# A change to a kernel

A Trainium2 kernel in raw Bass. Each change is traced through the code before it is run; then its result is given, and at the end why.

## The inputs

From the reference program:

~~~python
D_MODEL = 2048
BATCH = 1
SEQ = 256
DEPTH = 2
N_MEM = 256
MEM_HEADS = 4
MEM_HEAD_DIM = 128
MEM_WIDTH = MEM_HEADS * MEM_HEAD_DIM
MIX_WIDTH = D_MODEL
TOKEN_WIDTH = MIX_WIDTH - MEM_WIDTH
POOL_GROUPS = 4
POOL_WINDOWS = (2, 4, 8, 16)
POOL_GROUP_DIM = TOKEN_WIDTH // POOL_GROUPS
MLA_HEADS = 12
QK_NOPE_DIM = 128
QK_ROPE_DIM = 64
V_HEAD_DIM = 128
Q_LORA_RANK = 512
KV_LORA_RANK = 512
ROPE_THETA = 10000.0
Q_BLOCK = 128
MLA_SCALE = (QK_NOPE_DIM + QK_ROPE_DIM) ** -0.5
MLA_IN_WIDTH = Q_LORA_RANK + KV_LORA_RANK + QK_ROPE_DIM + MEM_WIDTH
MLA_OUT_WIDTH = MLA_HEADS * V_HEAD_DIM + MEM_WIDTH
D_FF = 5632
CONV_WIDTH = 3
N_POOL_LAYERS = (DEPTH + 1) // 2
N_MLA_LAYERS = DEPTH // 2
ALPHA = (2 * DEPTH) ** 0.25
BETA = (8 * DEPTH) ** -0.25
LN_EPS = 1e-5
RMS_EPS = 1e-6
kernel_name = "hybrid_pool_mla_memory_encoder"
~~~

The reference program's inputs, by name, type and shape:

~~~text
x: float32 [1, 256, 2048]
mem: float32 [1, 256, 2048]
positions: int32 [1, 256]
pool_w_in: float32 [1, 2048, 2048]
pool_group_w: float32 [1, 4, 384, 384]
pool_scale: float32 [1, 1536]
pool_w_out: float32 [1, 2048, 2048]
mla_w_in: float32 [1, 2048, 1600]
mla_q_norm_g: float32 [1, 512]
mla_kv_norm_g: float32 [1, 512]
mla_w_uq: float32 [1, 512, 2304]
mla_w_uk: float32 [1, 512, 1536]
mla_w_uv: float32 [1, 512, 1536]
mla_w_out: float32 [1, 2048, 2048]
mem_w_kv: float32 [2, 2048, 1024]
ln1_g: float32 [2, 2048]
ln1_b: float32 [2, 2048]
ln2_g: float32 [2, 2048]
ln2_b: float32 [2, 2048]
ffn_w_up: float32 [2, 2048, 11264]
ffn_conv_w: float32 [2, 3, 11264]
ffn_conv_b: float32 [2, 11264]
ffn_w_down: float32 [2, 5632, 2048]
~~~

## The kernel

This version passes the check below. Parts that the changes do not touch are left out, as marked.

~~~python
from contextlib import ExitStack
import concourse.bass as bass
from concourse import mybir
P = 128
F32 = mybir.dt.float32
F32R = mybir.dt.float32r
I32 = mybir.dt.int32
ALU = mybir.AluOpType
ACT = mybir.ActivationFunctionType
AX_X = mybir.AxisListType.X
RING = 4
UNIT = 1024
BANK = 512
HEAD = 128
ROPE = 64
WINDOWS = (2, 4, 8, 16)
PAD = 8
MAGIC = 1.5 * 2.0 ** 23
TWO_PI_PARTS = (6.28125, 1.9350051879882812e-03, 3.0199159819e-07)
class Steps:
    def __init__(self, engine, sem):
        self.engine, self.sem, self.n, self.turn = engine, sem, 0, 0
    def done(self, instruction):
        instruction.then_inc(self.sem, 1)
        self.n += 1
        return self.n
    def wait(self, n=None):
        self.engine.wait_ge(self.sem, (self.n if n is None else n) + self.turn)
    def loop(self, i, per_turn):
        self.first, self.per_turn = self.n, per_turn
        self.turn = i * per_turn
    def end_loop(self, turns):
        assert self.n - self.first == self.per_turn, (self.n - self.first, self.per_turn)
        self.turn = 0
        self.n = self.first + self.per_turn * turns
def encoder_trunk(nc, x, mem, positions, pool_w_in, pool_group_w, pool_scale, pool_w_out, mla_w_in,
                  mla_q_norm_g, mla_kv_norm_g, mla_w_uq, mla_w_uk, mla_w_uv, mla_w_out, mem_w_kv,
                  ln1_g, ln1_b, ln2_g, ln2_b, ffn_w_up, ffn_conv_w, ffn_conv_b, ffn_w_down, inv_freq, out):
    _, S, D = x.shape
    DEPTH = ffn_w_up.shape[0]
    FF = ffn_w_down.shape[1]
    KC = D // P
    FC = FF // P
    TB = S // P
    MEM_HEADS = mem_w_kv.shape[2] // (2 * HEAD)
    MLA_HEADS = mla_w_uk.shape[2] // HEAD
    QL = mla_w_uq.shape[1]
    LC = QL // P
    POOL_CH = D - MEM_HEADS * HEAD
    POOL_CHUNKS = POOL_CH // P
    GC = POOL_CHUNKS // len(WINDOWS)
    ALPHA = (2 * DEPTH) ** 0.25
    MEM_SCALE = HEAD ** -0.5
    MLA_SCALE = (HEAD + ROPE) ** -0.5
    assert (S, D, DEPTH, FC, MEM_HEADS, MLA_HEADS, LC) == (256, 2048, 2, 44, 4, 12, 4)
    UG = KC // 2
    DG = FC // 2
    FG = FC // 4
    U_IN0 = 2 * UG
    U_K = [0, U_IN0 + 4 * UG]
    U_GW = U_K[1] + UG
    U_OUT = [U_GW + 6, 0]
    U_V = [UG, U_OUT[0] + 4 * UG]
    U_UP = [U_V[1] + UG, 0]
    U_DOWN = [U_UP[0] + 2 * FG * UG, 0]
    U_IN1 = U_DOWN[0] + 4 * DG
    U_UQ = U_IN1 + 3 * UG + 2
    U_QR = U_UQ + 6
    U_UK = U_QR + 3
    U_UV = U_UK + 6
# ... lines 71 to 73 left out
    U_END = U_DOWN[1] + 4 * DG
    G_IN0, G_GW, G_OUT0 = 2, 7, 10
    G_K, G_V = [0, 6], [1, G_OUT0 + 4]
# ... lines 77 to 79 left out
    G_UQ = G_IN1 + 4
    G_QR = G_UQ + 3
    G_UK = G_QR + 2
    G_UV = G_UK + 3
    G_OUT1 = G_UV + 3
    G_OUT = [G_OUT0, G_OUT1]
    G_UP = [G_UP0, G_OUT1 + 4]
    G_DOWN = [G_DOWN0, G_OUT1 + 4 + 2 * FG]
    H_K, H_IN0 = [0, 5], 1
    H_GW = H_K[1] + 1
    H_OUT = [H_GW + 3, 0]
    H_UP = [H_OUT[0] + 3, 0]
    H_DOWN = [H_UP[0] + 2 * FG, 0]
    H_IN1 = H_DOWN[0] + 3
    H_UQ = H_IN1 + 4
    H_QR = H_UQ + 3
    H_UK = H_QR + 2
# ... lines 97 to 99 left out
    kv_scratch = nc.dram_tensor("kv_scratch", (P, 8 * S), F32, kind="Internal").ap()
    with ExitStack() as ctx:
        def sb(name, shape, dt=F32):
            return ctx.enter_context(nc.sbuf_tensor(name, shape, dt))
        def sem(name):
            return ctx.enter_context(nc.semaphore(name))
# ... lines 106 to 108 left out
        res = sb("res", [P, KC, S])
        KB = 1024
# ... lines 111 to 114 left out
        XY = base0
        AR = XY + KC * 2 * S * 4
        TR = AR + FC * 2 * S * 4
        assert nc.sbuf_base == TR + 3088 * 4, (nc.sbuf_base, TR)
        def at(name, shape, offset, dt=F32):
            return nc.alloc_sbuf_tensor_at(name, shape, dt, offset=offset)
        xy = at("xy", [P, KC, 2 * S], XY, F32R)
        act_hl = at("act_hl", [P, FC, 2 * S], AR, F32R)
        first_half = [at(f"first_half{k}", [P, 4, S], o) for k, o in ((0, AR + 32 * KB), (1, XY), (2, AR), (3, XY))]
# ... lines 124 to 137 left out
        u_pad = at("u_pad", [P, POOL_CHUNKS, S + 2 * PAD], AR + 32 * KB)
        win = [at(f"win{k}", [P, GC, S + 2 * PAD], TR + KB + 3264 * k) for k in range(2)]
        y_pool = [at(f"y_pool{k}", [P, 4, S], AR + (32 + 4 * k) * KB) for k in range(2)]
        pooled = at("pooled", [P, POOL_CHUNKS, 2 * S], AR + 65 * KB, F32R)
        qn_hl = at("qn_hl", [P, LC, 2 * S], AR, F32R)
        kvn_hl = at("kvn_hl", [P, LC, 2 * S], AR + 8 * KB, F32R)
        latent = at("latent", [P, LC, S], AR + 16 * KB)
        latent_sq = at("latent_sq", [P, LC, S], AR + 20 * KB)
        k_rope = at("k_rope", [P, 1, S], AR + 24 * KB)
        k_swap = at("k_swap", [P, 1, S], AR + 25 * KB)
        q_rope = at("q_rope", [P, MLA_HEADS // 2, S], AR + 26 * KB)
        q_swap = at("q_swap", [P, MLA_HEADS // 2, S], AR + 32 * KB)
        q_nope = at("q_nope", [P, MLA_HEADS, S], AR + 38 * KB)
        k_nope = at("k_nope", [P, MLA_HEADS, S], AR + 50 * KB)
        v_mla = at("v_mla", [P, TB, MLA_HEADS * HEAD], AR + 62 * KB)
        kv_back = at("kv_back", [P, 2, 4 * S], AR + 78 * KB)
        out_rows = at("out_rows", [P, TB, D], AR)
        h_pad = at("h_pad", [P, 4, S + 2], TR)
        gate = at("gate", [P, 4, S], TR + 4128)
        val = at("val", [P, 4, S], TR + 4128 + 4 * KB)
        probs = [at(f"probs{k}", [P, TB, S], TR + KB + 2 * KB * k) for k in range(3)]
        probs_t = [at(f"probs_t{k}", [P, TB, S], TR + 7 * KB + 2 * KB * k) for k in range(2)]
        soft = at("soft", [P, 4, 2 * 16], TR + 11 * KB)
        shift, mean, var, std, rstd, mean_rstd, fold_a = [at(n, [P, S], TR + KB * k) for k, n in enumerate(
            ["shift", "mean", "var", "std", "rstd", "mean_rstd", "fold_a"])]
        fold_b = at("fold_b", [P, 2, S], TR + 7 * KB)
        conv_col = sb("conv_col", [P, DEPTH, 4, 2 * FC])
        ln_col = sb("ln_col", [P, 4, DEPTH, KC])
        misc_col = sb("misc_col", [P, POOL_CHUNKS + 2 * LC])
        ident = sb("ident", [P, P])
        ones = sb("ones", [P, P])
        cos_t = sb("cos_t", [P, 1, S])
        sin_t = sb("sin_t", [P, 1, S])
        sign = sb("sign", [P, 1])
        freq = sb("freq", [P, 1])
        eps = sb("eps", [P, 1])
        inv_count = sb("inv_count", [P, len(WINDOWS), S])
        sqrt_warm = sb("sqrt_warm", [P, 1])
        silu_warm = sb("silu_warm", [P, 1])
        ps = ctx.enter_context(nc.psum_tensor("ps", [P, 8, BANK], F32))
        raw_landed = [sem(f"raw_landed{s}") for s in range(RING)]
        hi_ready = sem("hi_ready")
        lo_ready = sem("lo_ready")
# ... lines 181 to 192 left out
        x_hi = sem("x_hi")
        x_ready = sem("x_ready")
# ... lines 195 to 223 left out
        var_ready = sem("var_ready")
        std_ready = sem("std_ready")
        normed = sem("normed")
        affine = sem("affine")
# ... lines 228 to 251 left out
        def bank_set(g):
            return (g % 2) * 4
        def first_cols(g, nb=4):
            return ps[:, bank_set(g):bank_set(g) + nb, 0:S]
        def second_cols(g, nb=4):
            return ps[:, bank_set(g):bank_set(g) + nb, S:2 * S]
        def stat_banks(k):
            b = bank_set(LN_AT[k][4]) + 2
            return b, b + 1
        def head_bank(l, kind, n):
            n = {"scores": n % 3, "turned": 3 + n % 3, "out": 6 + n % 2}[kind]
            return (n + 4 * (1 - l)) % 8
        def wide(t, n):
            return t.to_broadcast([P, n, S])
        LN_AT = [(0, 0, U_OUT[0], UG, G_OUT[0], H_OUT[0]), (0, 1, U_DOWN[0], DG, G_DOWN[0], H_DOWN[0]),
                 (1, 0, U_OUT[1], UG, G_OUT[1], H_OUT[1]), (1, 1, U_DOWN[1], DG, G_DOWN[1], H_DOWN[1])]
        OUT_TURN = POOL_CHUNKS // 2
        PIECES = [(c, 1) for c in range(4)] + [(c, 2) for c in range(4, KC, 2)]
        NP = len(PIECES)
        U_NEXT = [U_V[1], U_IN1, U_UP[1], U_END]
        def pieces_in(j):
            return sum(c <= 2 * j + 1 for c, _ in PIECES)
        def splits_after(k, p):
            if k == 0:
                return min(U_NEXT[0] + RING + 2 + p, U_UP[0] + RING + 2)
            return U_NEXT[k] + min(PIECES[p][0] // 2, RING + 2 if k != 1 else KC)
        HEADS = [[("mem", h) for h in range(MEM_HEADS)],
                 [("mem", h) for h in range(MEM_HEADS)] + [("mla", h) for h in range(MLA_HEADS)]]
        HEAD0 = [0, MEM_HEADS]
        def y_chunk(l, n):
            kind, h = HEADS[l][n]
            return POOL_CHUNKS + h if kind == "mem" else h
        def n_loads(u):
            if U_QR <= u < U_QR + 3:
                return LC
            return 2 if U_GW <= u < U_GW + 6 or U_IN1 + 2 * UG <= u < U_IN1 + 2 * UG + 2 or U_UQ <= u < U_QR else 1
        def landed(u):
            return 16 * sum(n_loads(v) for v in range(u % RING, u + 1, RING))
        @block.sync
        def _(sp):
            def load(u, src, turn=0):
                s = u % RING
                if u >= RING:
                    sp.wait_ge(lo_ready, u - RING + 1 + turn)
                sp.dma_start(raw[:, s, :].rearrange("p (a b) -> p a b", a=2), src).then_inc(raw_landed[s], 16)
            def load_parts(u, parts):
                s = u % RING
                assert len(parts) == n_loads(u)
                sp.wait_ge(lo_ready, u - RING + 1)
                for cols, n, src in parts:
                    if cols is None:
                        dst = raw[:, s, :].rearrange("p (c w) -> p c w", c=8)[:, :, n * ROPE:(n + 1) * ROPE]
                    else:
                        dst = raw[:, s, cols].rearrange("p (a b) -> p a b", a=n)
                    sp.dma_start(dst, src).then_inc(raw_landed[s], 16)
            def rows(w):
                return w.rearrange("(c p) n -> p c n", p=P)
            def load_groups(u0, w, cols, n_units, first=0):
                for g, c in enumerate(cols):
                    for j in range(n_units):
                        r = 2 * ((j + first) % n_units)
                        load(u0 + g * n_units + j, rows(w)[:, r:r + 2, c:c + 512])
            def load_group_loop(u0, w, n_groups, n_units):
                with sp.Fori(0, n_groups // 2) as i:
                    for g in range(2):
                        for j in range(n_units):
                            load(u0 + g * n_units + j,
                                 rows(w)[:, 2 * j:2 * j + 2,
                                         bass.ds(i * 1024 + g * 512, 512)],
                                 i * (2 * n_units))
# ... lines 322 to 353 left out
            def load_ffn(l):
                with sp.Fori(0, FG) as i:
                    for h in range(2):
                        for j in range(UG):
                            load(U_UP[l] + h * UG + j,
                                 rows(ffn_w_up[l])[:, 2 * j:2 * j + 2, bass.ds(i * 512 + h * FF, 512)], i * (2 * UG))
                load_group_loop(U_DOWN[l], ffn_w_down[l], 4, DG)
# ... lines 361 to 405 left out
            def skip(n):
                state[0] = n
            return to, skip
        @block.scalar
        def _(act):
            step = Steps(act, act_step)
            def split(u, turn, turn16):
                s = u % RING
                act.wait_ge(raw_landed[s], landed(u) + turn16)
                if u >= RING:
                    act.wait_ge(units_done, u - RING + 1 + turn)
                act.activation(w_hi[:, s, :], raw[:, s, :], ACT.Copy).then_inc(hi_ready, 1)
            split_to, skip_to = walk(act, split)
            def half_out(e, g, dst, nb=4):
                split_to(e + RING)
                act.wait_ge(units_done, e)
                act.activation(dst, first_cols(g, nb), ACT.Copy).then_inc(halves, 1)
            for j in range(KC // 2):
                act.wait_ge(mem_turned, j + 1)
                act.activation(mem_hl[:, 2 * j:2 * j + 2, 0:S], ps[:, j, :].rearrange("p (a b) -> p a b", a=2),
                               ACT.Copy).then_inc(mem_hi, 1)
            split_to(RING)
            act.wait_ge(trig, 1)
# ... lines 429 to 431 left out
            def memory_keys(l):
                half_out(U_K[l] + UG, G_K[l], kv_mem[l][:, 0, :].rearrange("p (a b) -> p a b", a=4))
            memory_keys(0)
            split_to(U_IN0 + RING)
            for j in range(KC // 2):
                act.wait_ge(x_turned, j + 1)
                bank = ps[:, j % 4, :].rearrange("p (a b) -> p a b", a=2)
                act.activation(res[:, 2 * j:2 * j + 2, :], bank, ACT.Copy)
                act.activation(xy[:, 2 * j:2 * j + 2, 0:S], bank, ACT.Copy).then_inc(x_hi, 1)
            def attention(l):
                heads, h0 = HEADS[l], HEAD0[l]
                n = len(heads)
                for s in range(n + 3):
                    if s < n:
# ... lines 446 to 449 left out
                        for t in range(TB):
                            ins = act.activation(probs[s % 3][:, t, :], ps[:, head_bank(l, "scores", s), t * S:(t + 1) * S], ACT.Exp,
                                                 bias=soft[:, 1, 2 * s + t:2 * s + t + 1], scale=scale,
                                                 accum_out=soft[:, 2, 2 * s + t:2 * s + t + 1])
                        ins.then_inc(exps, 1)
                    if 2 <= s < n + 2:
                        h = s - 2
                        act.wait_ge(probs_turned, h0 + h + 1)
                        if h >= 2:
                            act.wait_ge(heads_out, h0 + h - 1)
                        act.activation(probs_t[h % 2][:].rearrange("p a b -> p (a b)"),
                                       ps[:, head_bank(l, "turned", h), :], ACT.Copy).then_inc(probs_t_ready, 1)
                    if s >= 3:
                        h = s - 3
                        act.wait_ge(heads_out, h0 + h + 1)
                        act.activation(xy[:, y_chunk(l, h), 0:S], ps[:, head_bank(l, "out", h), 0:S],
                                       ACT.Copy).then_inc(y_hi, 1)
            def layer_norm(k):
                l, which, u0, n_units, g0, _ = LN_AT[k]
                for g in range(3):
                    if g:
                        act.wait_ge(evacuated, g0 + g)
                    half_out(u0 + (g + 1) * n_units, g0 + g, first_half[k][:])
                    if g == 1:
                        act.wait_ge(stat_done, 3 * k + 1)
                        act.activation(shift[:], ps[:, stat_banks(k)[0], 0:S], ACT.Copy, scale=1.0 / 512) \
                            .then_inc(shift_ready, 1)
                        for gg, dst in ((0, sum_dd[k]), (1, squares[k])):
                            act.wait_ge(shifted, 4 * k + gg + 1)
                            act.activation(dst[:], res[:, 4 * gg:4 * gg + 4, :], ACT.Square).then_inc(squared, 1)
                    if g == 2:
                        act.wait_ge(sq_used, 2 * k + 1)
                        act.wait_ge(evacuated, g0 + 3)
                        act.activation(squares[k][:], res[:, 8:12, :], ACT.Square).then_inc(squared, 1)
                step.wait()
                step.done(act.activation(sqrt_warm[:], eps[:], ACT.Sqrt))
                split_to(u0 + 4 * n_units + RING - 1)
                act.wait_ge(sq_used, 2 * k + 2)
                for h in range(2):
                    act.wait_ge(shifted, 4 * k + 3 + h)
                    act.activation(squares[k][:, 2 * h:2 * h + 2, :], res[:, 12 + 2 * h:14 + 2 * h, :],
                                   ACT.Square).then_inc(squared, 1)
                split_to(u0 + 4 * n_units + RING + (k == 0))
                act.wait_ge(var_ready, k + 1)
                act.activation(std[:], var[:], ACT.Sqrt, bias=eps[:, 0:1]).then_inc(std_ready, 1)
                if k == 0:
                    split_to(U_NEXT[0] + RING + 2)
                for p, (c0, n) in enumerate(PIECES):
                    act.wait_ge(normed, NP * k + p + 1)
                    for c in range(c0, c0 + n):
                        ins = act.activation(res[:, c, :], res[:, c, :], ACT.Identity,
                                             scale=ln_col[:, 2 * which, l, c:c + 1],
                                             bias=ln_col[:, 2 * which + 1, l, c:c + 1])
                        if k < 3:
                            step.done(ins)
                    if k < 3:
                        step.wait()
                        act.activation(xy[:, c0:c0 + n, 0:S], res[:, c0:c0 + n, :], ACT.Copy).then_inc(x_hi, 1)
                        split_to(splits_after(k, p))
                    else:
                        ins.then_inc(affine, 1)
            def ffn(l):
                u0 = U_UP[l]
                A = RING + 2
                split_to(u0 + A)
                act.wait_ge(pad_zero, l + 1)
                act.activation(silu_warm[:], eps[:], ACT.Silu)
                with act.Fori(0, FG) as i:
                    def ahead(a, b):
                        for j in range(a, b):
                            split(u0 + j, i * (2 * UG), i * (2 * UG // RING * 16))
                    ahead(A, UG + RING)
                    act.wait_ge(units_done, i * (2 * UG) + (u0 + UG))
                    act.activation(h_pad[:, :, 1:S + 1], first_cols(G_UP[l]), ACT.Copy).then_inc(halves, 1)
                    ahead(UG + RING, UG + A + 4)
                    act.wait_ge(conv_gate, i + (FG * l + 1))
                    act.activation(gate[:], gate[:], ACT.Silu).then_inc(silu_done, 1)
                    ahead(UG + A + 4, 2 * UG + RING)
                    act.wait_ge(units_done, i * (2 * UG) + (u0 + 2 * UG))
                    act.activation(h_pad[:, :, 1:S + 1], first_cols(G_UP[l] + 1), ACT.Copy).then_inc(halves, 1)
                    ahead(2 * UG + RING, 2 * UG + A)
                    act.wait_ge(product, i + (FG * l + 1))
                    act.wait_ge(kv_saved, 16)
                    act.activation(act_hl[:, bass.ds(i * 4, 4), 0:S], val[:], ACT.Copy).then_inc(act_hi, 1)
                skip_to(u0 + A + 2 * FG * UG)
            half_out(U_IN0 + UG, G_IN0, q_mem[0][:])
# ... lines 536 to 538 left out
            for k in range(len(WINDOWS)):
# ... lines 540 to 543 left out
                act.activation(pooled[:, GC * k:GC * k + GC, 0:S], u_pad[:, GC * k:GC * k + GC, PAD:PAD + S],
                               ACT.Copy).then_inc(pool_hi, 1)
            attention(0)
            for g in range(3):
# ... lines 548 to 555 left out
                act.wait_ge(evacuated, G_GW + g + 1)
                act.activation(xy[:, 4 * g:4 * g + 4, 0:S], y_pool[g % 2][:], ACT.Copy).then_inc(pool_y_hi, 1)
            layer_norm(0)
            act.wait_ge(evacuated, G_V[1] + 1)
# ... lines 560 to 562 left out
            def latent_norm(n, e, g, gains):
# ... lines 564 to 569 left out
                act.wait_ge(lat_var, n + 1)
                act.activation(std[:], var[:], ACT.Sqrt).then_inc(lat_std, 1)
                split_to(e + RING + 2)
                act.wait_ge(lat_normed, n + 1)
# ... lines 574 to 576 left out
                step.wait()
                act.activation((qn_hl, kvn_hl)[n][:, :, 0:S], latent[:], ACT.Copy).then_inc(lat_hi, 1)
            def swap_halves(g, src, dst, quarters=range(4)):
                act.wait_ge(evacuated, g + 1)
                for q in quarters:
                    r, w = 32 * (q ^ 1), 32 * q
                    ins = act.activation(dst[w:w + 32, :, :], src[r:r + 32, :, :], ACT.Copy)
                ins.then_inc(swapped, 1)
# ... lines 585 to 603 left out
            for j in range(KC // 2):
                act.wait_ge(final_turned, j + 1)
                act.activation(out_rows[:, :, 2 * j * P:(2 * j + 2) * P],
                               ps[:, j, :].rearrange("p (t b) -> p t b", t=2), ACT.Copy).then_inc(out_copied, 1)
        @block.vector
        def _(dve):
            step = Steps(dve, dve_step)
            def split(u, turn, turn16):
                s = u % RING
                dve.wait_ge(hi_ready, u + 1 + turn)
                dve.tensor_tensor(w_lo[:, s, :], raw[:, s, :], w_hi[:, s, :], ALU.subtract).then_inc(lo_ready, 1)
            split_to, skip_to = walk(dve, split)
            def add_half(e, g, h, dst, nb=4):
                split_to(e + RING)
                dve.wait_ge(halves, h + 1)
                dve.tensor_tensor(dst, dst, second_cols(g, nb), ALU.add).then_inc(evacuated, 1)
            def rows_out(e, g, dst):
                split_to(e + RING)
                dve.wait_ge(units_done, e)
                b = bank_set(g)
                dve.tensor_copy(dst, ps[:, b:b + TB, :]).then_inc(evacuated, 1)
            for j in range(KC // 2):
                dve.wait_ge(mem_hi, j + 1)
                dve.tensor_tensor(mem_hl[:, 2 * j:2 * j + 2, S:2 * S], ps[:, j, :].rearrange("p (a b) -> p a b", a=2),
                                  mem_hl[:, 2 * j:2 * j + 2, 0:S], ALU.subtract).then_inc(mem_ready, 1)
            split_to(RING)
            dve.wait_ge(pos_landed, 32)
# ... lines 631 to 648 left out
            step.wait()
            dve.tensor_scalar(angle[:], angle[:], sign[:, 0:1], None, ALU.mult).then_inc(trig, 1)
            dve.tensor_scalar(turns[:], turns[:], -1.0, 1.5707964, ALU.mult, ALU.add).then_inc(trig, 1)
            def heads_of(t):
                return t.rearrange("p (a b) -> p a b", a=4)
            def memory_keys(l):
                add_half(U_K[l] + UG, G_K[l], H_K[l], heads_of(kv_mem[l][:, 0, :]))
            def memory_values(l):
                rows_out(U_V[l] + UG, G_V[l], kv_mem[l][:, 1, :].rearrange("p (a b) -> p a b", a=TB))
            memory_keys(0)
            memory_values(0)
            def x_lo(c, n, src):
                dve.tensor_tensor(xy[:, c:c + n, S:2 * S], src, xy[:, c:c + n, 0:S], ALU.subtract).then_inc(x_ready, 1)
            for j in range(KC // 2):
                dve.wait_ge(x_hi, j + 1)
                x_lo(2 * j, 2, ps[:, j % 4, :].rearrange("p (a b) -> p a b", a=2))
            for l in range(DEPTH):
# ... lines 666 to 668 left out
            dve.wait_ge(params_turned, 3)
            dve.tensor_copy(ln_col[:].rearrange("p a b c -> p (a b c)"), ps[:, 2, 0:P]).then_inc(params_ready, 1)
            dve.tensor_copy(misc_col[:], ps[:, 2, P:P + POOL_CHUNKS + 2 * LC]).then_inc(params_ready, 1)
            def attention(l):
                heads, h0 = HEADS[l], HEAD0[l]
                n = len(heads)
                for s in range(n + 3):
                    if s < n:
# ... lines 677 to 681 left out
                        step.wait()
                        dve.tensor_scalar(soft[:, 1, c], soft[:, 0, c], -scale, None, ALU.mult).then_inc(neg_max, 1)
                    if 1 <= s <= n:
                        c = slice(2 * (s - 1), 2 * (s - 1) + TB)
# ... lines 686 to 699 left out
            def layer_norm(k):
                l, which, u0, n_units, g0, h0 = LN_AT[k]
                def chunks(g):
                    return res[:, 4 * g:4 * g + 4, :]
                alpha = dict(scalar=ALPHA, op0=ALU.mult)
                shift4 = wide(shift[:].unsqueeze(1), 4)
                for g in range(3):
# ... lines 707 to 713 left out
                    step.wait()
                    dve.tensor_tensor(chunks(g), chunks(g), first_half[k][:], ALU.add).then_inc(evacuated, 1)
                    dve.wait_ge(evacuated, g0 + g + 1)
                    if g == 0:
                        step.done(dve.tensor_tensor(fold_b[:], res[:, 0:2, :], res[:, 2:4, :], ALU.add))
                        step.wait()
                        dve.tensor_tensor(fold_a[:], fold_b[:, 0, :], fold_b[:, 1, :], ALU.add).then_inc(col_sum, 1)
                    if g == 1:
                        dve.wait_ge(shift_ready, k + 1)
                        for gg in range(2):
                            dve.tensor_tensor(chunks(gg), chunks(gg), shift4, ALU.subtract).then_inc(shifted, 1)
                        for gg in (2, 3):
                            step.done(dve.scalar_tensor_tensor(out=chunks(gg), in0=chunks(gg), in1=shift4,
# ... lines 727 to 733 left out
                step.wait()
                dve.tensor_tensor(fold_a[:], fold_b[:, 0, :], fold_b[:, 1, :], ALU.add).then_inc(sums_ready, 1)
                dve.wait_ge(sums_ready, 2 * k + 1)
                dve.wait_ge(sq_used, 2 * k + 2)
                step.done(dve.tensor_tensor(fold_b[:], sum_dd[k][:, 0:2, :], sum_dd[k][:, 2:4, :], ALU.add))
                step.wait()
                dve.tensor_tensor(sum_dd[k][:, 0, :], fold_b[:, 0, :], fold_b[:, 1, :], ALU.add) \
                    .then_inc(sums_ready, 1)
                e = u0 + 4 * n_units
                split_to(e + RING - 1)
                dve.wait_ge(units_done, e)
                b3 = bank_set(g0 + 3)
                for h in range(2):
                    two = res[:, 12 + 2 * h:14 + 2 * h, :]
                    dve.tensor_tensor(two, two, ps[:, b3 + 2 * h:b3 + 2 * h + 2, 0:S], ALU.add).then_inc(shifted, 1)
                for h in range(2):
                    dve.wait_ge(shifted, 4 * k + 3 + h)
                    dve.tensor_tensor(sum_d[k][:, h, :], res[:, 12 + 2 * h, :], res[:, 13 + 2 * h, :],
                                      ALU.add).then_inc(tail_sum, 1)
                for h in range(2):
                    dve.wait_ge(squared, 5 * k + 4 + h)
                    dve.tensor_tensor(squares[k][:, 2 * h, :], squares[k][:, 2 * h, :], squares[k][:, 2 * h + 1, :],
                                      ALU.add).then_inc(tail_sum, 1)
                dve.sem_inc(evacuated, 1)
                b_d, b_dd = stat_banks(k)
                split_to(e + RING + (k == 0))
                dve.wait_ge(stat_done, 3 * k + 2)
                step.done(dve.tensor_scalar(mean[:], ps[:, b_d, 0:S], 1.0 / D, None, ALU.mult))
                step.wait()
                step.done(dve.tensor_tensor(mean_rstd[:], mean[:], mean[:], ALU.mult))
                step.wait()
                dve.wait_ge(stat_done, 3 * k + 3)
                dve.scalar_tensor_tensor(out=var[:], in0=ps[:, b_dd, 0:S], scalar=1.0 / D,
                                         in1=mean_rstd[:], op0=ALU.mult, op1=ALU.subtract).then_inc(var_ready, 1)
                dve.wait_ge(std_ready, k + 1)
                step.done(dve.reciprocal(rstd[:], std[:]))
                step.wait()
                step.done(dve.tensor_tensor(mean_rstd[:], mean[:], rstd[:], ALU.mult))
                if k == 0:
                    split_to(U_NEXT[0] + RING + 2)
                for p in range(NP + 1):
                    if p < NP:
                        c0, n = PIECES[p]
                        piece = res[:, c0:c0 + n, :]
                        step.done(dve.tensor_tensor(piece, piece, wide(rstd[:].unsqueeze(1), n), ALU.mult))
                        step.wait()
                        dve.tensor_tensor(piece, piece, wide(mean_rstd[:].unsqueeze(1), n), ALU.subtract) \
                            .then_inc(normed, 1)
                    if p >= 1 and k < 3:
                        c0, n = PIECES[p - 1]
                        dve.wait_ge(x_hi, KC // 2 + NP * k + p)
                        x_lo(c0, n, res[:, c0:c0 + n, :])
                        split_to(splits_after(k, p - 1))
            def ffn(l):
                u0 = U_UP[l]
                A = RING + 2
                split_to(u0 + A)
                dve.memset(h_pad[:, :, 0:1], 0.0)
                dve.memset(h_pad[:, :, S + 1:S + 2], 0.0).then_inc(pad_zero, 1)
                def convolve(dst, chunk, between=lambda: None):
                    def col(t, b):
                        return conv_col[:, l, t, bass.ds(chunk + b, 1)]
                    done = [step.done(dve.tensor_scalar(dst[:, b, :], h_pad[:, b, 1:S + 1], col(1, b), col(3, b),
                                                        ALU.mult, ALU.add)) for b in range(4)]
                    for t in (0, 2):
                        between()
                        for b in range(4):
                            step.wait(done[b])
                            done[b] = step.done(dve.scalar_tensor_tensor(
                                out=dst[:, b, :], in0=h_pad[:, b, t:t + S], scalar=col(t, b), in1=dst[:, b, :],
                                op0=ALU.mult, op1=ALU.add))
                with dve.Fori(0, FG) as i:
                    step.loop(i, 24)
                    at_ = [A]
                    def ahead(n):
                        for j in range(at_[0], n):
                            split(u0 + j, i * (2 * UG), 0)
                        at_[0] = n
                    def hidden(half):
                        g = G_UP[l] + half
                        dve.wait_ge(halves, i * 2 + (H_UP[l] + half + 1))
                        dve.tensor_tensor(h_pad[:, :, 1:S + 1], h_pad[:, :, 1:S + 1], second_cols(g), ALU.add) \
                            .then_inc(evacuated, 1)
                        dve.wait_ge(evacuated, i * 2 + (g + 1))
                    ahead(UG + RING)
                    hidden(0)
                    convolve(gate, i * 4, lambda: ahead(at_[0] + 1))
                    step.wait()
                    dve.sem_inc(conv_gate, 1)
                    ahead(2 * UG + RING)
                    hidden(1)
                    convolve(val, i * 4 + FC, lambda: ahead(at_[0] + 1))
                    assert at_[0] == 2 * UG + A
                    dve.wait_ge(silu_done, i + (FG * l + 1))
                    step.wait()
                    dve.tensor_tensor(val[:], val[:], gate[:], ALU.mult).then_inc(product, 1)
                    dve.wait_ge(act_hi, i + (FG * l + 1))
                    a = act_hl[:, bass.ds(i * 4, 4), :]
                    dve.tensor_tensor(a[:, :, S:2 * S], val[:], a[:, :, 0:S], ALU.subtract).then_inc(act_ready, 1)
                step.end_loop(FG)
                skip_to(u0 + A + 2 * FG * UG)
# ... lines 835 to 837 left out
            for k in range(len(WINDOWS)):
# ... lines 839 to 842 left out
                dve.wait_ge(windowed, k + 1)
                dve.tensor_tensor(u, win[(k + 1) % 2][:, :, PAD:PAD + S], u, ALU.subtract).then_inc(pool_diff, 1)
                dve.wait_ge(pool_hi, k + 1)
                p = pooled[:, GC * k:GC * k + GC, :]
                dve.tensor_tensor(p[:, :, S:2 * S], u, p[:, :, 0:S], ALU.subtract).then_inc(pooled_ready, 1)
            attention(0)
            for g in range(3):
# ... lines 850 to 858 left out
                y = xy[:, 4 * g:4 * g + 4, :]
                dve.tensor_tensor(y[:, :, S:2 * S], yp[:], y[:, :, 0:S], ALU.subtract).then_inc(pool_y_ready, 1)
            layer_norm(0)
            memory_values(1)
            ffn(0)
            layer_norm(1)
            def latent_norm(n, e, g, h):
# ... lines 866 to 869 left out
                step.wait()
                dve.tensor_tensor(sq[:, 0, :], sq[:, 0, :], sq[:, 1, :], ALU.add).then_inc(lat_sum, 1)
                split_to(e + RING + 1)
                dve.wait_ge(lat_stat, n + 1)
# ... lines 874 to 882 left out
                hl = (qn_hl, kvn_hl)[n]
                dve.tensor_tensor(hl[:, :, S:2 * S], latent[:], hl[:, :, 0:S], ALU.subtract).then_inc(latent_ready, 1)
            def rotate(n, t, swap, width):
                dve.wait_ge(swapped, (1, 3)[n - 1])
                step.done(dve.tensor_tensor(t[:], t[:], cos_t[:].to_broadcast([P, width, S]), ALU.mult))
                step.done(dve.tensor_tensor(swap[:], swap[:], sin_t[:].to_broadcast([P, width, S]), ALU.mult))
                step.wait()
                dve.tensor_tensor(t[:], t[:], swap[:], ALU.add).then_inc(rope_ready, 1)
            latent_norm(0, U_IN1 + UG, G_IN1, H_IN1)
            latent_norm(1, U_IN1 + 2 * UG, G_IN1 + 1, H_IN1 + 1)
# ... lines 893 to 912 left out
        def _(pool):
# ... lines 914 to 921 left out
            for k, w in enumerate(WINDOWS):
# ... lines 923 to 926 left out
                for t in range(S - h + 1, S):
                    pool.memset(inv_count[:, k, t:t + 1], 1.0 / (S - t + h))
            pool.wait_ge(mem_turned, KC // 2)
            pool.memset(u_pad[:, :, 0:PAD], 0.0)
            pool.memset(u_pad[:, :, PAD + S:], 0.0).then_inc(pads_ready, 1)
            pool.wait_ge(pads_ready, 1)
            for k, w in enumerate(WINDOWS):
# ... lines 934 to 948 left out
                pool.tensor_tensor(win[(k + 1) % 2][:, :, PAD:PAD + S], src[:, :, PAD:PAD + S],
                                   wide(inv_count[:, k:k + 1, :], GC), ALU.mult).then_inc(windowed, 1)
            for k in range(4):
                for g in range(1, 3):
                    pool.wait_ge(squared, 5 * k + g + 1)
                    if g > 1:
                        pool.wait_ge(sq_used, 2 * k + g - 1)
                    pool.tensor_tensor(sum_dd[k][:], sum_dd[k][:], squares[k][:], ALU.add).then_inc(sq_used, 1)
        @block.tensor
        def _(pe):
# ... lines 959 to 992 left out
            def banks_free(g, turn=0):
                pe.wait_ge(evacuated, g - 1 + turn)
            def xy_chunk(j):
                return lambda c: xy[:, 2 * j + c, :]
            def column_sums(bank, src):
                return pe.matmul(ps[:, bank, 0:S], ones[:], src, start=True, stop=True)
# ... lines 999 to 1006 left out
            def memory_group(u, g, kind):
                for j in range(UG):
                    pe.wait_ge(mem_ready, j + 1)
                    (multiply, multiply_rows)[kind](u + j, g, lambda c: mem_hl[:, 2 * j + c, :], 2,
                                                    first=j == 0, last=j == UG - 1)
# ... lines 1012 to 1016 left out
            for j in range(KC // 2):
                if j >= 4:
                    pe.wait_ge(x_ready, j - 3)
                for c in range(2):
                    for t in range(TB):
# ... lines 1022 to 1025 left out
            for l in range(DEPTH):
                pe.wait_ge(x_ready, 5 + l)
                for t in range(4):
                    ins = pe.transpose(ps[:, l, t * 2 * FC:(t + 1) * 2 * FC], conv_rows[:, l, t, :],
                                       ident[0:2 * FC, 0:2 * FC])
                ins.then_inc(params_turned, 1)
            pe.wait_ge(x_ready, 7)
            n_misc = POOL_CHUNKS + 2 * LC
            pe.transpose(ps[:, 2, 0:P], ln_rows[:], ident[:])
# ... lines 1035 to 1080 left out
            def early_sums(k):
                b_d, b_dd = stat_banks(k)
                pe.wait_ge(sums_ready, 2 * k + 2)
                pe.matmul(ps[:, b_d, 0:S], ones[:], fold_a[:], start=True, stop=False)
                pe.matmul(ps[:, b_dd, 0:S], ones[:], sum_dd[k][:, 0, :], start=True, stop=False)
            def last_sums(k):
                for i, (bank, rows_) in enumerate(zip(stat_banks(k), ((sum_d[k], (0, 1)), (squares[k], (0, 2))))):
                    for h in range(2):
                        pe.wait_ge(tail_sum, 4 * k + 2 * i + h + 1)
                        ins = pe.matmul(ps[:, bank, 0:S], ones[:], rows_[0][:, rows_[1][h], :], start=False, stop=h == 1)
                    ins.then_inc(stat_done, 1)
            def mix_out(l):
                k = 2 * l
                n_heads = HEAD0[l] + len(HEADS[l])
                for g in range(4):
# ... lines 1096 to 1101 left out
                    for j in range(UG):
# ... lines 1103 to 1110 left out
                        if g == 1 and j == 4:
                            pe.wait_ge(col_sum, k + 1)
                            column_sums(stat_banks(k)[0], fold_a[:]).then_inc(stat_done, 1)
                        if g == 2 and j == 0:
                            pe.wait_ge(shift_ready, k + 1)
# ... lines 1116 to 1129 left out
            def ffn(l):
                k = 2 * l + 1
                with pe.Fori(0, FG) as i:
                    for h in range(2):
                        g = G_UP[l] + h
                        banks_free(g, i * 2)
                        if h == 0:
                            pe.wait_ge(var_ready, 2 * l + 1)
                        for j in range(UG):
                            if h == 0:
                                pe.wait_ge(x_ready, KC // 2 + NP * 2 * l + pieces_in(j))
                            multiply(U_UP[l] + h * UG + j, g, xy_chunk(j), 2, first=j == 0, last=j == UG - 1,
                                     turn=i * (2 * UG))
                flat = act_hl[:].rearrange("p a b -> p (a b)")
                loops = (DG - 6) // RING
                for g in range(4):
                    gg, u = G_DOWN[l] + g, U_DOWN[l] + g * DG
                    banks_free(gg)
                    if g == 2:
                        pe.wait_ge(shift_ready, k + 1)
                    for j in range(2):
                        pe.wait_ge(act_ready, FG * l + 1)
                        multiply(u + j, gg, lambda c: act_hl[:, 2 * j + c, :], 2, first=j == 0, narrow=g == 3)
                    pe.wait_ge(act_ready, FG * l + FG - 2)
                    with pe.Fori(0, loops) as i:
                        for j in range(RING):
                            multiply(u + 2 + j, gg,
                                     lambda c: flat[:, bass.ds(i * (2 * RING * 2 * S) + (4 + 2 * j + c) * 2 * S, 2 * S)],
                                     2, turn=i * RING, narrow=g == 3)
                    if g == 1:
                        pe.wait_ge(col_sum, k + 1)
                        column_sums(stat_banks(k)[0], fold_a[:]).then_inc(stat_done, 1)
                    if g == 3:
                        early_sums(k)
                    pe.wait_ge(act_ready, FG * l + FG)
                    for j in range(DG - RING, DG):
                        multiply(u + j, gg, lambda c: act_hl[:, 2 * j + c, :], 2, last=j == DG - 1,
                                 narrow=g == 3)
                last_sums(k)
            pe.wait_ge(params_ready, 4)
            for g in range(4):
                banks_free(G_IN0 + g)
                for j in range(UG):
                    if g == 0:
                        pe.wait_ge(x_ready, j + 1)
                        if j == 0:
                            pe.wait_ge(x_ready, 8)
                    multiply(U_IN0 + g * UG + j, G_IN0 + g, xy_chunk(j), 2, first=j == 0, last=j == UG - 1)
            banks_free(G_K[1])
# ... lines 1179 to 1207 left out
            g = G_IN1
            pe.wait_ge(var_ready, 2)
            for n in range(2):
                banks_free(g + n)
                for j in range(UG):
                    if n == 1 and j == 2:
                        pe.wait_ge(lat_sum, 1)
                        column_sums(bank_set(g), latent_sq[:, 0, :]).then_inc(lat_stat, 1)
                    pe.wait_ge(x_ready, KC // 2 + NP + pieces_in(j))
                    multiply(U_IN1 + n * UG + j, g + n, xy_chunk(j), 2, first=j == 0, last=j == UG - 1)
            pe.wait_ge(lat_var, 1)
# ... lines 1219 to 1233 left out
            for r in range(3):
# ... lines 1235 to 1239 left out
                for b in range(2):
                    for c in range(LC):
# ... lines 1242 to 1244 left out
                        if c == LC - 1:
                            pe.matmul(bank[:, S:2 * S], lo, xc[:, 0:S], start=False, stop=False)
                            ins = pe.matmul(bank, hi, xc, start=False, stop=True)
                        else:
                            pe.matmul(bank, hi, xc, start=c == 0, stop=False)
                            pe.matmul(bank[:, S:2 * S], lo, xc[:, 0:S], start=False, stop=False)
                ins.then_inc(units_done, 1)
            pe.wait_ge(latent_ready, 2)
            for n in range(3):
                banks_free(G_UK + n)
                for j in range(2):
                    multiply(U_UK + 2 * n + j, G_UK + n, lambda c: kvn_hl[:, 2 * j + c, :], 2, first=j == 0, last=j == 1)
            for n in range(3):
                banks_free(G_UV + n)
                for j in range(2):
                    multiply_rows(U_UV + 2 * n + j, G_UV + n, lambda c: kvn_hl[:, 2 * j + c, :], 2,
                                  first=j == 0, last=j == 1)
            pe.wait_ge(evacuated, G_UV + 2)
            pe.wait_ge(kv_loaded, 16)
            attention(1)
            mix_out(1)
            ffn(1)
            pe.wait_ge(var_ready, 4)
            pe.wait_ge(evacuated, G_DOWN[1] + 4)
            for j in range(KC // 2):
                pe.wait_ge(affine, pieces_in(j))
                for t in range(TB):
                    for c in range(2):
                        ins = pe.transpose(ps[:, j, t * 2 * P + c * P:t * 2 * P + (c + 1) * P],
                                           res[:, 2 * j + c, t * P:(t + 1) * P], ident[:])
                ins.then_inc(final_turned, 1)
LN_EPS = 1e-5
RMS_EPS = 1e-6
_INS = ["x", "mem", "positions", "pool_w_in", "pool_group_w", "pool_scale", "pool_w_out", "mla_w_in", "mla_q_norm_g",
        "mla_kv_norm_g", "mla_w_uq", "mla_w_uk", "mla_w_uv", "mla_w_out", "mem_w_kv", "ln1_g", "ln1_b", "ln2_g",
        "ln2_b", "ffn_w_up", "ffn_conv_w", "ffn_conv_b", "ffn_w_down"]
def kernel(**inputs):
    import numpy as _np
    import concourse.bacc as _bacc
    from concourse import mybir as _mybir
    from concourse.bass_utils import run_bass_kernel_spmd as _run
    nc = _bacc.Bacc("TRN2", target_bir_lowering=False, num_devices=1)
    arrays, args = {}, []
    for name in _INS:
        a = _np.ascontiguousarray(inputs[name])
        arrays[f"in_{name}_dram"] = a
        args.append(nc.dram_tensor(f"in_{name}_dram", a.shape, _mybir.dt.from_np(a.dtype), kind="ExternalInput").ap())
    half = ROPE // 2
    freqs = _np.float32(10000.0) ** (-_np.arange(0, ROPE, 2, dtype=_np.float32) / _np.float32(ROPE))
    arrays["rotary_freq"] = _np.ascontiguousarray(_np.tile(freqs, P // half).reshape(P, 1).astype(_np.float32))
    args.append(nc.dram_tensor("rotary_freq", (P, 1), _mybir.dt.float32, kind="ExternalInput").ap())
    shape = inputs["x"].shape
    args.append(nc.dram_tensor("out_0_dram", shape, _mybir.dt.float32, kind="ExternalOutput").ap())
# ... lines 1298 to 1301 left out
~~~

## The check

Each version is built for the chip and then run in the instruction-level simulator with its race detector on. The run must end, and the outputs must be finite and agree with the reference within bounds. A version can fail by a data race, a semaphore race, a deadlock, NaN or inf, wrong values, a read of memory that it has not written, or a refusal by the build. The simulator fills memory that was never written with NaN and refuses most reads of bytes that still belong to an earlier tile. The race detector takes semaphore waits and drains, with what follows from them, as order. Queue order serves between TensorE's matmuls and transposes, except in the row-tile case below; on another engine it does not order a compute instruction's write after an earlier compute instruction's read, whatever the distance. It also counts as data races, when nothing orders them, two engines on one PSUM bank and 32-partition quadrant, reads included; two matmuls from different row tiles of one tiling mode into one bank and quadrant; and two Pool instructions in which different Q7 cores both read or both write the same 16 partitions, the cores being counted from each operand's start partition. A wait on an engine's compute instruction covers its earlier compute instructions. Most reads of SBUF or PSUM bytes last written under another tensor's name are refused, padding included.

## Change 1, to the kernel above

~~~diff
--- before.py
+++ after.py
@@ -158,8 +158,8 @@
         probs = [at(f"probs{k}", [P, TB, S], TR + KB + 2 * KB * k) for k in range(3)]
         probs_t = [at(f"probs_t{k}", [P, TB, S], TR + 7 * KB + 2 * KB * k) for k in range(2)]
         soft = at("soft", [P, 4, 2 * 16], TR + 11 * KB)
-        shift, mean, var, std, rstd, mean_rstd, fold_a = [at(n, [P, S], TR + KB * k) for k, n in enumerate(
-            ["shift", "mean", "var", "std", "rstd", "mean_rstd", "fold_a"])]
+        shift, mean, var, std, rstd, mean_sq, fold_a = [at(n, [P, S], TR + KB * k) for k, n in enumerate(
+            ["shift", "mean", "var", "std", "rstd", "mean_sq", "fold_a"])]
         fold_b = at("fold_b", [P, 2, S], TR + 7 * KB)
         conv_col = sb("conv_col", [P, DEPTH, 4, 2 * FC])
         ln_col = sb("ln_col", [P, 4, DEPTH, KC])
@@ -268,13 +268,15 @@
         OUT_TURN = POOL_CHUNKS // 2
         PIECES = [(c, 1) for c in range(4)] + [(c, 2) for c in range(4, KC, 2)]
         NP = len(PIECES)
+        EARLY = 3
         U_NEXT = [U_V[1], U_IN1, U_UP[1], U_END]
         def pieces_in(j):
             return sum(c <= 2 * j + 1 for c, _ in PIECES)
         def splits_after(k, p):
             if k == 0:
                 return min(U_NEXT[0] + RING + 2 + p, U_UP[0] + RING + 2)
-            return U_NEXT[k] + min(PIECES[p][0] // 2, RING + 2 if k != 1 else KC)
+            first_left = RING if p > 1 else RING - 1
+            return U_NEXT[k] + max(first_left, min(PIECES[p][0] // 2, RING + 2 if k != 1 else KC))
         HEADS = [[("mem", h) for h in range(MEM_HEADS)],
                  [("mem", h) for h in range(MEM_HEADS)] + [("mla", h) for h in range(MLA_HEADS)]]
         HEAD0 = [0, MEM_HEADS]
@@ -469,11 +471,13 @@
                 for g in range(3):
                     if g:
                         act.wait_ge(evacuated, g0 + g)
-                    half_out(u0 + (g + 1) * n_units, g0 + g, first_half[k][:])
                     if g == 1:
+                        split_to(u0 + 2 * n_units + 1)
                         act.wait_ge(stat_done, 3 * k + 1)
                         act.activation(shift[:], ps[:, stat_banks(k)[0], 0:S], ACT.Copy, scale=1.0 / 512) \
                             .then_inc(shift_ready, 1)
+                    half_out(u0 + (g + 1) * n_units, g0 + g, first_half[k][:])
+                    if g == 1:
                         for gg, dst in ((0, sum_dd[k]), (1, squares[k])):
                             act.wait_ge(shifted, 4 * k + gg + 1)
                             act.activation(dst[:], res[:, 4 * gg:4 * gg + 4, :], ACT.Square).then_inc(squared, 1)
@@ -489,25 +493,33 @@
                     act.wait_ge(shifted, 4 * k + 3 + h)
                     act.activation(squares[k][:, 2 * h:2 * h + 2, :], res[:, 12 + 2 * h:14 + 2 * h, :],
                                    ACT.Square).then_inc(squared, 1)
-                split_to(u0 + 4 * n_units + RING + (k == 0))
+                if k == 0:
+                    split_to(U_NEXT[0] + 1)
                 act.wait_ge(var_ready, k + 1)
                 act.activation(std[:], var[:], ACT.Sqrt, bias=eps[:, 0:1]).then_inc(std_ready, 1)
                 if k == 0:
                     split_to(U_NEXT[0] + RING + 2)
+                bias = ln_col[:, 2 * which + 1, l, :]
+                def add_bias(p):
+                    c0, n = PIECES[p]
+                    if k < 3:
+                        act.wait_ge(x_ready, KC // 2 + NP * k + p + 1)
+                    for c in range(c0, c0 + n):
+                        ins = act.activation(res[:, c, :], res[:, c, :], ACT.Identity, bias=bias[:, c:c + 1])
+                    ins.then_inc(affine, 1)
                 for p, (c0, n) in enumerate(PIECES):
                     act.wait_ge(normed, NP * k + p + 1)
+                    if k == 3:
+                        add_bias(p)
+                        continue
                     for c in range(c0, c0 + n):
-                        ins = act.activation(res[:, c, :], res[:, c, :], ACT.Identity,
-                                             scale=ln_col[:, 2 * which, l, c:c + 1],
-                                             bias=ln_col[:, 2 * which + 1, l, c:c + 1])
-                        if k < 3:
-                            step.done(ins)
-                    if k < 3:
-                        step.wait()
-                        act.activation(xy[:, c0:c0 + n, 0:S], res[:, c0:c0 + n, :], ACT.Copy).then_inc(x_hi, 1)
-                        split_to(splits_after(k, p))
-                    else:
-                        ins.then_inc(affine, 1)
+                        ins = act.activation(xy[:, c, 0:S], res[:, c, :], ACT.Identity, bias=bias[:, c:c + 1])
+                    ins.then_inc(x_hi, 1)
+                    if p:
+                        add_bias(p - 1)
+                    split_to(splits_after(k, p))
+                if k < 3:
+                    add_bias(NP - 1)
             def ffn(l):
                 u0 = U_UP[l]
                 A = RING + 2
@@ -756,33 +768,45 @@
                                       ALU.add).then_inc(tail_sum, 1)
                 dve.sem_inc(evacuated, 1)
                 b_d, b_dd = stat_banks(k)
-                split_to(e + RING + (k == 0))
+                if k == 0:
+                    split_to(e + RING + 1)
                 dve.wait_ge(stat_done, 3 * k + 2)
                 step.done(dve.tensor_scalar(mean[:], ps[:, b_d, 0:S], 1.0 / D, None, ALU.mult))
                 step.wait()
-                step.done(dve.tensor_tensor(mean_rstd[:], mean[:], mean[:], ALU.mult))
+                step.done(dve.tensor_tensor(mean_sq[:], mean[:], mean[:], ALU.mult))
                 step.wait()
                 dve.wait_ge(stat_done, 3 * k + 3)
                 dve.scalar_tensor_tensor(out=var[:], in0=ps[:, b_dd, 0:S], scalar=1.0 / D,
-                                         in1=mean_rstd[:], op0=ALU.mult, op1=ALU.subtract).then_inc(var_ready, 1)
+                                         in1=mean_sq[:], op0=ALU.mult, op1=ALU.subtract).then_inc(var_ready, 1)
+                gain, bias = ln_col[:, 2 * which, l, :], ln_col[:, 2 * which + 1, l, :]
+                def centre(p):
+                    c0, n = PIECES[p]
+                    piece = res[:, c0:c0 + n, :]
+                    step.done(dve.tensor_tensor(piece, piece, wide(mean[:].unsqueeze(1), n), ALU.subtract))
+                for p in range(EARLY):
+                    centre(p)
                 dve.wait_ge(std_ready, k + 1)
                 step.done(dve.reciprocal(rstd[:], std[:]))
-                step.wait()
-                step.done(dve.tensor_tensor(mean_rstd[:], mean[:], rstd[:], ALU.mult))
                 if k == 0:
                     split_to(U_NEXT[0] + RING + 2)
                 for p in range(NP + 1):
                     if p < NP:
                         c0, n = PIECES[p]
-                        piece = res[:, c0:c0 + n, :]
-                        step.done(dve.tensor_tensor(piece, piece, wide(rstd[:].unsqueeze(1), n), ALU.mult))
+                        if p >= EARLY:
+                            centre(p)
                         step.wait()
-                        dve.tensor_tensor(piece, piece, wide(mean_rstd[:].unsqueeze(1), n), ALU.subtract) \
-                            .then_inc(normed, 1)
+                        for c in range(c0, c0 + n):
+                            ins = dve.scalar_tensor_tensor(out=res[:, c, :], in0=res[:, c, :], scalar=gain[:, c:c + 1],
+                                                           in1=rstd[:], op0=ALU.mult, op1=ALU.mult)
+                        ins.then_inc(normed, 1)
                     if p >= 1 and k < 3:
                         c0, n = PIECES[p - 1]
                         dve.wait_ge(x_hi, KC // 2 + NP * k + p)
-                        x_lo(c0, n, res[:, c0:c0 + n, :])
+                        for c in range(c0, c0 + n):
+                            ins = dve.scalar_tensor_tensor(out=xy[:, c, S:2 * S], in0=res[:, c, :],
+                                                           scalar=bias[:, c:c + 1], in1=xy[:, c, 0:S],
+                                                           op0=ALU.add, op1=ALU.subtract)
+                        ins.then_inc(x_ready, 1)
                         split_to(splits_after(k, p - 1))
             def ffn(l):
                 u0 = U_UP[l]
@@ -1267,7 +1291,7 @@
             pe.wait_ge(var_ready, 4)
             pe.wait_ge(evacuated, G_DOWN[1] + 4)
             for j in range(KC // 2):
-                pe.wait_ge(affine, pieces_in(j))
+                pe.wait_ge(affine, NP * 3 + pieces_in(j))
                 for t in range(TB):
                     for c in range(2):
                         ins = pe.transpose(ps[:, j, t * 2 * P + c * P:t * 2 * P + (c + 1) * P],
~~~

### Trace

1. The hunks, in order.
- Tile names: `mean_rstd` becomes `mean_sq`, at the same address.
- Constants: `EARLY = 3`, and `splits_after` gets a floor of `RING - 1` or `RING` for k > 0.
- ScalarE `layer_norm`, g == 1: the `shift` copy moves ahead of `half_out`, after `split_to(u0 + 2 * n_units + 1)`. It touches `stat_done`, `shift_ready` and stat bank 0.
- ScalarE tail: `split_to(u0 + 4 * n_units + RING + (k == 0))` becomes `split_to(U_NEXT[0] + 1)`, only for k == 0. The bias goes straight into `xy` hi, and `add_bias` writes `res` later, with `x_ready` and `affine`.
- VectorE tail: the split is kept for k == 0 only, as `split_to(e + RING + 1)`. `centre` reads `mean`, the gain multiplies with `rstd`, and the low half uses the bias.
- TensorE end: `affine` is waited at `NP * 3 + pieces_in(j)`.

2. The moved shift. For the FFN layers DG = 22 and `loops` = (22 - 6) // 4 = 4. TensorE therefore runs 18 units of group 1 before `column_sums`. Does the new `split_to(u0 + 2 * n_units + 1)` need units that come after those sums? Its last unit, u0 + 44, waits `units_done` >= u0 + 41, past the sums. The sums need `col_sum`, which VectorE gives after group 0's evacuation, and the units up to u0 + 39 are split first. ScalarE then passes. TensorE's wait on `shift_ready` is at g == 2, and group 1 needs only units below u0 + 44. No cycle arises. The stat bank lies in group 0's bank set while group 1 uses the other set, and g == 2 waits `shift_ready`, so the banks stay apart.

3. `mean` and `rstd` now live longer. The FFN's `h_pad` memsets lie over bytes of both. The last `centre` is followed by `step.wait()`. The last `rstd` read increments `normed`, ScalarE waits on it before `x_hi`, and VectorE waits on that `x_hi` before leaving. Both reads are ordered before the memset.

4. `centre` against older accesses to `res`. ScalarE's squares of chunks 0 to 11 feed Pool, and VectorE waits `sq_used` at 2k + 2. The tail reads feed `tail_sum`, then TensorE, then `stat_done` 3k + 3, which VectorE waits on. `mean` was followed by `step.wait()`. For p < 3 the `step.wait()` in the piece loop covers both `centre` and the reciprocal. Closed.

5. `ln_col` is now read by VectorE, its own writer. Is that write ordered before the read? The copy increments `params_ready`, TensorE waits `params_ready` at 4 before input group 0, ScalarE's half copies wait on `units_done`, and VectorE waits on `halves`. That chain orders it. The `[P, 1]` scalars and the SBUF operands are legal for both engines.

6. The piece pipeline. PIECES has 4 + 6 = 10 entries. At p = 0 ScalarE writes `xy` hi and increments `x_hi`. At p = 1 it waits `normed`, writes `xy`, then waits `x_ready` at 8 + 10k + 1. VectorE gives that after `normed` 2 and `x_hi` 1. A middle piece, p = 5, waits 8 + 10k + 5 in the same pattern, and the last `add_bias(9)` waits 8 + 10k + 10. VectorE's split before each low half was already made by ScalarE one piece earlier. The in-place bias is ordered after VectorE's read of the same chunk by that wait. The arithmetic is (d - mean) * gain * rstd + bias, as before. `affine` collects 10 per layer, so 30 + `pieces_in(j)` is the right count at the end.

7. `splits_after` for k = 1: the floor gives 3 for p of 0 and 1, 4 up to p = 6, then 5, 6, 7. Unit U_IN1 + 4 waits for U_IN1 to be done, which needs two pieces. At p = 7 they are ready. For k = 2 the cap is 6, the FFN's entry value A. These counts fit.

8. The k == 0 tail, in numbers. UG = 8, U_IN0 = 16, U_K[1] = 48, U_GW = 56, U_OUT[0] = 62. In `LN_AT[0]`, u0 = 62 and n_units = 8, so e = 62 + 32 = 94. `U_NEXT[0]` is U_V[1] = U_OUT[0] + 4 * UG, also 94.
ScalarE: `split_to(u0 + 4 * n_units + RING - 1)` is `split_to(97)`. Two squares follow, then `split_to(U_NEXT[0] + 1)` is `split_to(95)`. That is below the 97 already asked for. Next comes `act.wait_ge(var_ready, k + 1)`.
VectorE: `split_to(e + RING - 1)` is 97 also. After the tail sums comes `split_to(e + RING + 1)`, which is `split_to(99)`.

9. Does VectorE's call need something that ScalarE has not yet given? The body of `walk` is left out. Both engines use it, and the call `split_to(e + RING)` before waiting `units_done` at e fits an exclusive bound. VectorE then has units 97 and 98 to split. For unit 97 it executes `dve.wait_ge(hi_ready, u + 1 + turn)` with 98. With ScalarE stopped at 97, `hi_ready` stands at 97, for units 0 to 96. An inclusive bound gives the same gap: 97 is ScalarE's last unit and VectorE asks up to 99.

10. Can another instruction raise `hi_ready`, or had ScalarE split further before? The only printed increment is in ScalarE's `split`. The preceding group-2 `half_out` asks for u0 + 24 + 4 = 90, below 97. ScalarE's next split, `split_to(U_NEXT[0] + RING + 2)` = 100, stands after the `var_ready` wait and the square root. `var_ready` comes only from VectorE's `scalar_tensor_tensor` into `var`, which stands after its `split_to(99)`. ScalarE waits for `var_ready` 1, and VectorE waits for `hi_ready` 98 that only ScalarE can give. The cycle is closed and does not depend on timing. TensorE can finish group 3 and `last_sums` without breaking it.

11. The other layers. For k > 0 both engines drop the split before the variance, so both have split to e + 3 and ScalarE owes nothing. The cycle exists at k = 0 alone, but that is the first layer norm of every run.

12. Weighing. The lifetimes of `mean` and `rstd`, the new `ln_col` reader, the biased `res` and the shift move all close through named waits. The k == 0 split bounds do not: 97 on ScalarE against 99 on VectorE, with `var_ready` behind the gap. The forecast is that the first layer norm stops with ScalarE and VectorE waiting on each other, on every schedule and before any output is written.

Verdict before the run: it deadlocks (chance of passing: 4 in 100).

### Result

The version deadlocked.

~~~text
DeadlockException: Deadlock detected!
simulate(): machine quiescent with 46 timeline(s) still parked — deadlock:
  core 0 I-2042: parked on SemWait { wait: SyncWait { sync_type: semaphore, id: 152, ant_name: Some("var_ready"), wait_mode: sem_ge_imm, wait_value: Some(1), wait_reg: None }, receive_overhead_ns: 8 }
  core 0 I-346: parked on SemWait { wait: SyncWait { sync_type: semaphore, id: 105, ant_name: Some("lo_ready"), wait_mode: sem_ge_imm, wait_value: Some(98), wait_reg: None }, receive_overhead_ns: 0 }
  core 0 I-3907: parked on SemWait { wait: SyncWait { sync_type: semaphore, id: 104, ant_name: Some("hi_ready"), wait_mode: sem_ge_imm, wait_value: Some(98), wait_reg: None }, receive_overhead_ns: 7 }
  core 0 I-5836: parked on SemWait { wait: SyncWait { sync_type: semaphore, id: 150, ant_name: Some("squared"), wait_mode: sem_ge_imm, wait_value: Some(7), wait_reg: None }, receive_overhead_ns: 35 }
  core 0 I-7722: parked on SemWait { wait: SyncWait { sync_type: semaphore, id: 105, ant_name: Some("lo_ready"), wait_mode: sem_ge_imm, wait_value: Some(98), wait_reg: None }, receive_overhead_ns: 29 }
[cut]
~~~

## Trying a fix

Steps 8 to 10 found it: I-2042 waits for `var_ready` 1 while I-3907 waits for `hi_ready` 98, with ScalarE stopped at 97, which `split_to(U_NEXT[0] + 1)`, 95, does not raise. ScalarE's bound must be 99, the target of VectorE's `split_to(e + RING + 1)`; the message is cut.

~~~diff
--- before.py
+++ after.py
@@ -495,5 +495,5 @@
                                    ACT.Square).then_inc(squared, 1)
                 if k == 0:
-                    split_to(U_NEXT[0] + 1)
+                    split_to(U_NEXT[0] + RING + 1)
                 act.wait_ge(var_ready, k + 1)
                 act.activation(std[:], var[:], ACT.Sqrt, bias=eps[:, 0:1]).then_inc(std_ready, 1)
~~~

With the bound at 94 + 4 + 1 = 99, ScalarE raises `hi_ready` for units 97 and 98 before it waits for `var_ready`, so VectorE can reach `var`. The kernel before the change used the same bound here. The risk is a fault that the deadlock hid: the delayed `add_bias`, its `affine` counts or the moved `shift` copy, partly against left-out lines. The printed waits close these, so a pass is likely. Chance of passing: 88 in 100.

The patched version passed the check.

The pass confirms that the k == 0 cycle is gone and that the rest of the change, the late bias included, holds in the simulator; the patched version was not run on a chip. The patch cures the fault with the bound that the kernel had before the change. It gives up only one part of the change, the lower ScalarE target at k == 0. The words "must be 99" above are too strict: what the cycle turns on is that VectorE's target before `var_ready` is no higher than ScalarE's, so lowering VectorE's target to ScalarE's would open this cycle too (not run). The printed lines show no second place to mend.

## Why change 1 failed

The rule comes from the code: an engine must not wait for a result whose producer first needs an increment that the waiting engine gives only later. Before the change, both engines asked for `split_to(u0 + 4 * n_units + RING + (k == 0))` or its equal through `e`, so neither owed the other a unit. A chip would hang too (not run). The Trainium skill's page "Debugging Trainium Hangs" names unsatisfiable semaphore waits as a cause of hangs.

The trace in hindsight. The forecast was right, and steps 8 to 10 decided it. The body of `walk` is left out. Step 9 inferred an exclusive bound and also tested an inclusive one. The parked wait on `hi_ready` 98, for unit 97, settles it as exclusive. The patched version keeps the moved shift, the longer life of `mean` and `rstd`, and the late bias, so the closures in steps 2 to 7 agree with the simulator's pass; that pass settles nothing about the chip.

To carry over. When a change alters how far one engine splits ahead of a wait, compute the unit bounds of both engines at that point. Confirm that the producer's bound reaches the consumer's before the producer waits on the consumer's later result, with the special layer (`k == 0` here) worked separately.
